# A change to a kernel

A Trainium2 kernel in Tile. Each change is traced through the code before it is run; then its result is given, and at the end why.

## The inputs

From the reference program:

~~~python
D_MODEL = 1024
BATCH = 1
SEQ = 1024
DEPTH = 1
DEC_BATCH = 8
DEC_SEQ = 1
PAST_LEN = 8192
PAGE_SIZE = 128
MIX_WIDTH = 2 * D_MODEL
CONV_CH = MIX_WIDTH // 2
CONV_GROUPS = 16
SHORT_CONV_W = 3
SSM_CH = MIX_WIDTH - CONV_CH
SSM_HEAD_DIM = 64
SSM_HEADS = SSM_CH // SSM_HEAD_DIM
SSM_GROUPS = 2
SSM_STATE = 128
SSM_CONV_W = 4
SSM_CHUNK = 128
XBC_CH = SSM_CH + 2 * SSM_GROUPS * SSM_STATE
IN_COLS = 3 * CONV_CH + SSM_CH + XBC_CH + SSM_HEADS
D_FF = 4 * D_MODEL
ALPHA = (2 * DEPTH) ** 0.25
BETA = (8 * DEPTH) ** -0.25
LN_EPS = 1e-5
RMS_EPS = 1e-5
kernel_name = 'hymba_style_shortconv_mamba2_deepnorm_adaln_step'
_first_inputs = setup_inputs
_narrow_inputs = setup_inputs
~~~

The reference program's inputs, by name, type and shape:

~~~text
x_prompt: float32 [1, 1024, 1024]
x_sample: float32 [8, 1, 1024]
state_conv: float32 [1, 8, 2, 1024]
state_ssm_conv: float32 [1, 8, 3, 1536]
state_ssm: float32 [1, 8, 16, 64, 128]
c_prompt: float32 [1, 1024]
c_sample: float32 [8, 1024]
w_ada: float32 [1, 1024, 6144]
b_ada: float32 [1, 6144]
w_in: float32 [1, 1024, 5648]
conv_w: float32 [1, 3, 1024]
conv_norm_w: float32 [1, 1024]
ssm_conv_w: float32 [1, 4, 1536]
ssm_conv_b: float32 [1, 1536]
dt_bias: float32 [1, 16]
a_log: float32 [1, 16]
d_skip: float32 [1, 16]
ssm_norm_w: float32 [1, 1024]
w_out: float32 [1, 2048, 1024]
ln1_g: float32 [1, 1024]
ln1_b: float32 [1, 1024]
w_up: float32 [1, 1024, 4096]
w_down: float32 [1, 4096, 1024]
ln2_g: float32 [1, 1024]
ln2_b: float32 [1, 1024]
~~~

## The kernel

This version passes the check below. Parts that the changes do not touch are left out, as marked.

~~~python
from contextlib import ExitStack
import numpy as np
import concourse.bacc as bacc
import concourse.bass as bass
import concourse.tile as tile
from concourse import mybir
from concourse.bass_utils import run_bass_kernel_spmd
F32 = mybir.dt.float32
F32R = mybir.dt.float32r
AF = mybir.ActivationFunctionType
ALU = mybir.AluOpType
PSUM = bass.MemoryType.PSUM
DRAM = bass.MemoryType.DRAM
P = 128
D = 1024
TP = 1024
NS = 8
T = TP + NS
NB = 3
BW = T // NB
KD = D // P
HEADS = 16
HD = 64
NST = 128
DFF = 4096
EPS = 1e-5
ALPHA = 2.0 ** 0.25
V_CONVW = 0
V_CNORM = V_CONVW + 24
V_SCW = V_CNORM + 8
V_SCB = V_SCW + 48
V_DSK = V_SCB + 12
V_SNORM = V_DSK + 8
V_G1 = V_SNORM + 8
V_B1 = V_G1 + 8
V_G2 = V_B1 + 8
V_B2 = V_G2 + 8
V_BADA = V_B2 + 8
NV = V_BADA + 48
M_SH1, M_SC1, M_G1, M_SH2, M_SC2, M_G2 = (8 * i for i in range(6))
MMB = 4
SLOTS = {"raw": 2, "whi": 2, "wlo": 2, "G": 2, "xg": 2, "yc": 2}
NFB = 2
NFA = (DFF // P - 6 * NFB) // 4
def blk(ap, lo, hi):
    return ap[:, lo * BW:hi * BW].rearrange("p (b n) -> p b n", n=BW)
def build(tc, ctx, a):
    nc = tc.nc
    dma = nc.sync.dma_start
    act = nc.scalar.activation
    ts = nc.vector.tensor_scalar
    tt = nc.vector.tensor_tensor
    stt = nc.vector.scalar_tensor_tensor
    mm = nc.tensor.matmul
    cp = ctx.enter_context(tc.tile_pool(name="cp", bufs=1))
    sp = ctx.enter_context(tc.tile_pool(name="sp", bufs=1))
    pm = ctx.enter_context(tc.tile_pool(name="pm", bufs=MMB, space=PSUM))
    pq = ctx.enter_context(tc.tile_pool(name="pq", bufs=7 - MMB, space=PSUM))
    dp = ctx.enter_context(tc.tile_pool(name="dp", bufs=1, space=DRAM))
    uid = [0]
    def nm(s):
        uid[0] += 1
        return f"{s}_{uid[0]}"
    def slab(tag, dt=F32):
        return sp.tile([P, T], dt, tag=tag, name=nm(tag), bufs=SLOTS.get(tag, 1))
    def tmp(w=T):
        return sp.tile([P, w], F32, tag="t", name=nm("t"), bufs=4)
    def psm():
        return pm.tile([P, 512], F32, tag="mm", name=nm("mm"))
    def psa():
        return pq.tile([P, 512], F32, tag="ada", name=nm("ada"), bufs=1)
    def pss():
        return pq.tile([P, 512], F32, tag="sm", name=nm("sm"))
    def const(name, shape):
        t = cp.tile(list(shape), F32, tag=name, name=name)
        dma(t, a[name])
        return t
    cs = const("cs", (P, KD, 32))
    vec = const("vec", (P, NV))
    sel = const("sel", (P, 18))
    bada = vec[:, V_BADA:V_BADA + 48]
    for t0 in (M_SC1, M_G1, M_SC2, M_G2):
        nc.vector.tensor_scalar_add(bada[:, t0:t0 + 8], bada[:, t0:t0 + 8], 1.0)
    eps = cp.tile([P, 1], F32, tag="eps", name="eps")
    nc.vector.memset(eps, EPS)
    def after(ins, first):
        tc.add_manual_dep(ins.ins, first.ins.name, mybir.DependencyInfo(
            mybir.DependencyClass.NoSync, mybir.DependencyReason.DATA), reason="table")
    def log_exp_tables():
        return tc.keep_in_program_order(nc.scalar.preload_act_table_set("natural_log_exp_and_others"))
    def rsqrt(y, v, w, tables=None):
        ins = act(y, v, AF.Ln)
        if tables is not None:
            after(ins, tables)
        act(y, y, AF.Exp, scale=-0.5)
        act(w, y, AF.Square)
        stt(w, w, -0.5, v, op0=ALU.mult, op1=ALU.mult)
        stt(y, w, 1.5, y, op0=ALU.add, op1=ALU.mult)
    def vc(base, j):
        return vec[:, base + j:base + j + 1]
    def wsplit(src, w=1024, tags=None):
        def part(tag, dt):
            if tags is None:
                return sp.tile([P, w], dt, tag=tag, name=nm(tag), bufs=2)
            tag = tags["raw whi wlo".split().index(tag)]
            return sp.tile([P, w], dt, tag=tag, name=nm(tag), bufs=SLOTS.get(tag, 1))
        raw = part("raw", F32)
        dma(raw, src)
        hi = part("whi", F32R)
        nc.scalar.copy(hi, raw)
        lo = part("wlo", F32R)
        tt(lo, raw, hi, op=ALU.subtract)
# ... lines 113 to 133 left out
    def prefetch():
        if order:
            name, *ix = order.pop(0)
            tags = ix.pop() if isinstance(ix[-1], tuple) else None
            src = a[name]
            for i in ix:
                src = src[i]
            ahead.append(((name, *ix), wsplit(src, 768 if name == "wdb" else 1024, tags)))
    def weights(*key):
        if not ahead:
            prefetch()
        got, w = ahead.pop(0)
        assert got == key, (got, key)
        prefetch()
        return w
    def split(src, thi, tlo):
        nc.scalar.copy(thi, src)
        tt(tlo, src, thi, op=ALU.subtract)
    def cols(ap, b):
        return ap[:, b * BW:(b + 1) * BW]
    def term(ps, w, x, i, n, b):
        ko, xh, xl = x
        w_h, w_l = (t[:, ko * P:(ko + 1) * P] for t in w)
        for q, (wt, xt) in enumerate(((w_h, xh), (w_h, xl), (w_l, xh))):
            mm(ps[:, :BW], wt, cols(xt, b), start=(i == 0 and q == 0), stop=(i == n - 1 and q == 2))
    def product(w, ks, evac, blocks=range(NB)):
        for b in blocks:
            ps = psm()
            for i, x in enumerate(ks):
                term(ps, w, x, i, len(ks), b)
            evac(b, ps[:, :BW])
            if not quiet[0]:
                next(background, None)
    mod = cp.tile([P, 48, 9], F32, tag="mod", name="mod")
    def ada_part(ps, kp, w):
        for g in range(4):
            k2, half_ = g % 2, g // 2
            c = k2 * 512 + half_ * 256
            mm(ps[32 * g:32 * g + 32, :256], cs[:, 2 * kp + k2, :], w[:, c:c + 256],
               start=(kp == 0), stop=(kp == KD // 2 - 1), tile_position=(0, 32 * g))
    def ada_out(ps, rows):
        sb = sp.tile([P, 256], F32, tag="asb", name=nm("asb"))
        nc.scalar.copy(sb, ps[:, :256])
        pt = pss()
        for q in range(4):
            c = (q % 2) * P
            mm(pt[:, q * 9:(q + 1) * 9], sb[:, c:c + P], sel[:, 9 * (q // 2):9 * (q // 2) + 9], start=True, stop=True)
        pt3 = pt[:, :36].rearrange("p (q c) -> p q c", c=9)
        for q0, q1, r in rows:
            tt(mod[:, r:r + q1 - q0, :], pt3[:, q0:q1, :],
               bada[:, r:r + q1 - q0].unsqueeze(2).to_broadcast([P, q1 - q0, 9]), op=ALU.add)
    def ada_load(n, kp, tag="aw"):
        w = slab(tag)[:, :1024]
        dma(w, a["wada"][n, kp])
        return w
    def ada_later():
        w = ada_load(4, 0)
        for i in range(32):
            yield
            yield
            yield
            n, kp = 4 + i // 4, i % 4
            if kp == 0:
                ps = psa()
            ada_part(ps, kp, w)
            if i < 31:
                w = ada_load(4 + (i + 1) // 4, (i + 1) % 4)
            if kp == 3:
                yield
                ada_out(ps, ((0, 4, (M_G1, M_SH2, M_SC2, M_G2)[(n - 4) // 2] + 4 * (n % 2)),))
    background = ada_later()
    quiet = [True]
    uh = [slab(f"U{2 * j}", F32R) for j in range(KD)]
    ul = [slab(f"U{2 * j + 1}", F32R) for j in range(KD)]
    stage = [f"C{i}" for i in range(4)] + ["yc", "yc", "yt", "st", "G", "G", "xg", "xg", "U14", "U15", "aw", "C0"]
    xin = []
    for q in range(4):
        ps = psa()
        for kp in range(4):
            ada_part(ps, kp, ada_load(q, kp, stage[4 * q + kp]))
        for j in (2 * q, 2 * q + 1):
            x = slab(f"S{j}")
            dma(x, a["xT"][j])
            xin.append(x)
        if q < 2:
            prefetch()
        ada_out(ps, ((0, 2, M_SH1 + 2 * q), (2, 4, M_SC1 + 2 * q)))
        for j in (2 * q, 2 * q + 1):
            x, s, b = xin[j], mod[:, M_SC1 + j], mod[:, M_SH1 + j]
            tt(x[:, TP:], x[:, TP:], s[:, 1:9], op=ALU.mult)
            ts(x[:, :TP], x[:, :TP], s[:, 0:1], b[:, 0:1], op0=ALU.mult, op1=ALU.add)
            tt(x[:, TP:], x[:, TP:], b[:, 1:9], op=ALU.add)
            split(x, uh[j], ul[j])
    wdt = sp.tile([P, KD * 16], F32, tag="cbm", name="wdt")
    dma(wdt, a["wdt"])
    tri = const("tri", (P, P))
    low = const("low", (P, P))
    ident = const("ident", (P, P))
    ones = const("ones", (P, P))
    half = const("half", (P, P))
    id16 = const("id16", (32, 16))
    dtv = const("dtv", (P, 34))
    sct = const("sct", (P, 8 * NS * 2))
    sst = const("sst", (P, 12 * NS * 3))
    ku = [(k, uh[k], ul[k]) for k in range(KD)]
    todo = []
    def project(m, evac):
        product(weights("win", m), ku, evac)
        if todo:
            todo.pop(0)()
    ncp = cp.tile([P, 8, 2], F32, tag="ncp", name="ncp")
    nsp = cp.tile([P, 12, 3], F32, tag="nsp", name="nsp")
    def padded(taps):
        w = taps - 1 + T + NS * taps
        t = tmp(w)
        nc.vector.memset(t[:, 0:taps - 1], 0.0)
        body = t[:, taps - 1:taps - 1 + T]
        tail = t[:, taps - 1 + T:w].rearrange("p (b k) -> p b k", k=taps)
        return t, w, body, tail
    def convolve(t, w, taps, tail, state, wt, out_p, out_s):
        nc.vector.tensor_copy(tail[:, :, 0:taps - 1], state)
        nc.vector.tensor_copy(tail[:, :, taps - 1], t[:, taps - 1 + TP:taps - 1 + T])
        n = w - taps + 1
        r = tmp(n)
        act(r, t[:, 0:n], AF.Copy, scale=wt(0))
        for k in range(1, taps):
            stt(r, t[:, k:k + n], wt(k), r, op0=ALU.mult, op1=ALU.add)
        nc.gpsimd.tensor_copy(out_p, t[:, TP:TP + taps - 1])
        nc.gpsimd.tensor_copy(out_s, tail[:, :, 1:taps])
        first = taps - 1 + T
        nc.vector.tensor_copy(r[:, TP:T], r[:, first:first + NS * taps].rearrange("p (b k) -> p b k", k=taps)[:, :, 0]
                              if first + NS * taps <= n else
                              r[:, first:first + (NS - 1) * taps + 1:taps])
        return r
    sst4 = sst.rearrange("p (i b k) -> p i b k", i=12, k=3)
    sct4 = sct.rearrange("p (i b k) -> p i b k", i=8, k=2)
    def xbc(i, dst):
        t, w, body, tail = padded(4)
        project(32 + i, lambda b, ps: nc.scalar.copy(cols(body, b), ps))
        xbc_conv(i, dst, t, w, tail)
    def xbc_conv(i, dst, t, w, tail):
        r = convolve(t, w, 4, tail, sst4[:, i], lambda k: vc(V_SCW + 12 * k, i), nsp[:, i], sst4[:, i])
        act(dst, r[:, :T], AF.Silu, bias=vc(V_SCB, i))
    bc = [slab(f"C{i}") for i in range(4)]
    xs = [slab(f"S{j}") for j in range(8)]
    pair0 = [(padded(4), weights("win", 40 + i)) for i in range(2)]
    banks = [(i, b, psm() if i == 0 or b == 0 else pss()) for i, b in ((0, 0), (0, 1), (0, 2), (1, 0), (1, 1), (1, 2))]
    for k in range(KD):
        for i, b, ps in banks:
            term(ps, pair0[i][1], ku[k], k, KD, b)
    for i, b, ps in banks:
        nc.scalar.copy(cols(pair0[i][0][2], b), ps[:, :BW])
    quiet[0] = False
    for i in range(2):
        t, w, body, tail = pair0[i][0]
        xbc_conv(8 + i, bc[i], t, w, tail)
    for i in range(2, 4):
        xbc(8 + i, bc[i])
    wdt3 = wdt.rearrange("p (k h) -> p k h", h=16)
    wds = sp.tile([P, KD, 32], F32R, tag="asb", name="wds")
    nc.scalar.copy(wds[:, :, 0:16], wdt3)
    tt(wds[:, :, 16:32], wdt3, wds[:, :, 0:16], op=ALU.subtract)
    dts = tmp()
    for b in range(NB):
        pd = psm()
        for k in range(KD):
            for q, x in enumerate((uh[k], ul[k])):
                mm(pd[:32, :BW], wds[:, k, :], cols(x, b), start=(k == 0 and q == 0), stop=(k == KD - 1 and q == 1))
        nc.scalar.copy(cols(dts[:32], b), pd[:32, :BW])
    NC = TP // P
    DW = NC * HEADS + NS
    def dt_rows(dst, src, bias):
        tt(dst, src[0], bias, op=ALU.add)
        tt(dst, dst, src[1], op=ALU.add)
    def small(tag, w=DW, dt=F32, p=P):
        return cp.tile([p, w], dt, tag=tag, name=tag)
    dt0 = small("dt0")
    nc.vector.memset(dt0, 0.0)
    dta = small("dta")
    dds = cp.tile([16, 2 * NS], F32, tag="dds", name="dds")
    acs = small("acs", 128)
    acd = dp.tile([P, P], F32, tag="acd", name="acd")
    e1d = dp.tile([2, NC * 8, P], F32, tag="e1d", name="e1d")
    e2, e3 = small("e2", 128), small("e3", 128)
    ddx = cp.tile([P, 8, 16], F32, tag="ddx", name="ddx")
    bcd = dp.tile([NS, 512], F32, tag="bcd", name="bcd")
    def dt_start():
        pt = pss()
        for c in range(NC):
            nc.tensor.transpose(pt[:, c * 32:(c + 1) * 32], dts[:32, c * P:(c + 1) * P], ident[:32, :32])
        p4 = pt[:, :256].rearrange("p (c q h) -> p c q h", q=2, h=16)
        dt_rows(dt0[:, :128].rearrange("p (c h) -> p c h", h=16), (p4[:, :, 0], p4[:, :, 1]),
                dtv[:, 0:16].unsqueeze(1).to_broadcast([P, NC, 16]))
        mm(pt[:16, 256:264], id16, dts[:32, TP:T], start=True, stop=True)
        tt(dt0[:16, 128:136], pt[:16, 256:264], dtv[:16, 32:33].to_broadcast([16, NS]), op=ALU.add)
        softplus()
        act(dtv, dtv, AF.Exp)
        stt(dta[:, :128].rearrange("p (c h) -> p c h", h=16), dt0[:, :128].rearrange("p (c h) -> p c h", h=16), -1.0,
            dtv[:, 16:32].unsqueeze(1).to_broadcast([P, NC, 16]), op0=ALU.mult, op1=ALU.mult)
        nc.vector.tensor_copy(dds[:, 0:NS], dt0[:16, 128:136])
        stt(dds[:, NS:], dt0[:16, 128:136], -1.0, dtv[:16, 33:34].to_broadcast([16, NS]), op0=ALU.mult, op1=ALU.mult)
        act(dds[:, NS:], dds[:, NS:], AF.Exp)
# ... lines 336 to 339 left out
        for dst, w in ((e2, low), (e3, ones)):
# ... lines 341 to 345 left out
        rows = tmp(2 * P)
# ... lines 347 to 353 left out
        pt = pss()
# ... lines 355 to 360 left out
        sel = tmp()
# ... lines 362 to 369 left out
        act(dt1, dt1, AF.Exp, scale=-1.0)
        ts(dt2, dt1, 2.0, None, op0=ALU.add)
        nc.vector.reciprocal(dt2, dt2)
        tt(dt1, dt1, dt2, op=ALU.mult)
        tt(dt2, dt1, dt1, op=ALU.mult)
# ... lines 375 to 379 left out
        tt(dt3, dt3, dt1, op=ALU.mult)
        ts(dt0, dt0, 0.0, None, op0=ALU.max)
        stt(dt0, dt3, 2.0, dt0, op0=ALU.mult, op1=ALU.add)
    wide = {}
    def sample_step(j):
        g = j // 4
        if j % 4 == 0:
            for i, nme in ((g, "b"), (2 + g, "c")):
                wide[nme] = sp.tile([P, NS, P], F32, tag="G", name=nm("G"), bufs=2)
                dma(wide[nme], bcd[:, i * P:(i + 1) * P].partition_broadcast(P))
        s0, w0 = (sp.tile([P, NS, NST], F32, tag="xg", name=nm("xg"), bufs=2) for _ in range(2))
        dma(s0, a["ssm"][j])
        xdt = sp.tile([P, NS], F32, tag="xdt", name=nm("xdt"))
# ... lines 393 to 397 left out
        ptt(s0, s0, w0, op=ALU.add)
# ... lines 399 to 401 left out
    def sample_end(j, x, w0):
        ys = sp.tile([P, NS], F32, tag="ys", name=nm("ys"))
        nc.vector.tensor_reduce(ys, w0, axis=mybir.AxisListType.X, op=ALU.add)
        stt(x, x, vc(V_DSK, j), ys, op0=ALU.mult, op1=ALU.add)
    dt_start()
    pending = []
    def sample(j):
        if j < 8:
            got = sample_step(j)
        if pending:
            sample_end(*pending.pop())
        if j < 8:
            pending.append((j, *got))
# ... lines 415 to 417 left out
    st = sp.tile([P, D], F32, tag="st", name="st")
    def heads(ap, c, g):
        return ap[:, c * 16 + 8 * g:c * 16 + 8 * g + 8].unsqueeze(2).to_broadcast([P, 8, HD])
    def hview(ap):
        return ap.rearrange("p (h d) -> p h d", d=HD)
    def ssd_pre(c):
        sl = slice(c * P, (c + 1) * P)
        xg = [sp.tile([P, 2, 512], F32, tag="xg", name=nm("xg"), bufs=2) for _ in range(2)]
# ... lines 426 to 428 left out
        cbm = sp.tile([P, 2, P], F32, tag="cbm", name=nm("cbm"))
# ... lines 430 to 433 left out
        bt = sp.tile([P, 2 * P], F32, tag="bt", name=nm("bt"))
        nc.scalar.copy(bt, pb[:, :2 * P])
        Gs = []
        for g in range(2):
            G = sp.tile([P, 8, P], F32, tag="G", name=nm("G"), bufs=2)
# ... lines 439 to 450 left out
        yt = sp.tile([P, 8, P], F32, tag="yt", name=nm("yt"))
# ... lines 452 to 485 left out
    def ssd_end(c, yt):
        sl = slice(c * P, (c + 1) * P)
        for j in range(8):
            x = xs[j][:, sl]
            stt(x, x, vc(V_DSK, j), yt[:, j], op0=ALU.mult, op1=ALU.add)
    ycd = [dp.tile([P, T], F32, tag=f"ycd{j}", name=f"ycd{j}") for j in range(8)]
    def stat(dst, w, src, n, b0=0, b1=NB):
        for b in range(b0, b1):
            c = slice(b * BW, (b + 1) * BW)
            pn = pss()
            mm(pn[:, :BW], w, src[:, c], start=True, stop=True)
            act(dst[:, c], pn[:, :BW], AF.Identity, bias=eps, scale=1.0 / n)
    def gated(j):
        gc = tmp()
        project(8 + j, lambda b, ps: nc.scalar.copy(cols(gc, b), ps))
        t, w, body, tail = padded(3)
        project(16 + j, lambda b, ps: tt(cols(body, b), ps, cols(gc, b), op=ALU.mult))
        r = convolve(t, w, 3, tail, sct4[:, j], lambda k: vc(V_CONVW + 8 * k, j), ncp[:, j], sct4[:, j])
        y = slab("yc")
        project(j, lambda b, ps: tt(cols(y, b), ps, cols(r, b), op=ALU.mult))
        return y
    def gated_norm(j, y):
        sq = tmp()
        act(sq, y, AF.Square)
        stat(sq, half, sq, HD)
        rs = tmp()
        rsqrt(rs, sq, tmp(), tables)
        stt(y, y, vc(V_CNORM, j), rs, op0=ALU.mult, op1=ALU.mult)
        dma(ycd[j], y)
    tables = log_exp_tables()
    y = gated(0)
# ... lines 517 to 532 left out
    def pair(tags):
        return [slab(t, F32R) for t in tags]
    kc = []
    def conv_operand(k):
        y = tmp()
        dma(y, ycd[k])
        h, l = pair(early[k] if k < 4 else (f"U{2 * k}", f"U{2 * k + 1}"))
        split(y, h, l)
        kc.append((k, h, l))
    for g in range(2):
        for j in range(4 * g, 4 * g + 4):
            sz = tmp()
            project(24 + j, lambda b, ps: act(cols(sz, b), ps, AF.Silu))
            if 2 <= j < 6:
                conv_operand(j - 2)
            tt(xs[j], xs[j], sz, op=ALU.mult)
            if j % 4 == 0:
                acc = slab("yc")
                act(acc, xs[j], AF.Square)
            else:
                act(sz, xs[j], AF.Square)
                nc.gpsimd.tensor_tensor(acc, acc, sz, op=ALU.add)
        if g:
            for k in range(4, 8):
                conv_operand(k)
        stat(acc, ones, acc, 512)
        rs = tmp()
        rsqrt(rs, acc, tmp(), log_exp_tables())
        for j in range(4 * g, 4 * g + 4):
            stt(xs[j], xs[j], vc(V_SNORM, j), rs, op0=ALU.mult, op1=ALU.mult)
    for _ in background:
        pass
    quiet[0] = True
    x1 = [slab(f"U{m}") for m in range(8)]
    def gate_add(dst, ps, row, m, b):
        lo, hi = b * BW, min((b + 1) * BW, TP)
        stt(dst[:, lo:hi], ps[:, :hi - lo], mod[:, row + m, 0:1], dst[:, lo:hi], op0=ALU.mult, op1=ALU.add)
        if b == NB - 1:
            gs = sp.tile([P, NS], F32, tag="gs", name=nm("gs"))
            tt(gs, ps[:, hi - lo:], mod[:, row + m, 1:9], op=ALU.mult)
            tt(dst[:, TP:T], dst[:, TP:T], gs, op=ALU.add)
    for m in range(8):
        dma(x1[m], a["xT"][m])
        act(x1[m], x1[m], AF.Copy, scale=ALPHA)
        product(weights("wout", 0, m), kc, lambda b, ps: gate_add(x1[m], ps, M_G1, m, b))
    ks = []
    for k in range(8):
        h, l = pair(("yc", "yc") if k == 0 else early[k - 1] if k < 5 else (f"U{2 * k - 2}", f"U{2 * k - 1}"))
        split(xs[k], h, l)
        ks.append((k, h, l))
    class Norm:
        def __init__(self, x, tags):
            self.x = x
            self.base, self.s, self.q = [slab(t) for t in tags]
        def add(self, m, b0, b1):
            c = slice(b0 * BW, b1 * BW)
            x = self.x[m]
            if m == 0:
                self.total(self.base, (x,), P, b0, b1)
            tt(x[:, c], x[:, c], self.base[:, c], op=ALU.subtract)
            if m == 0:
                act(self.q[:, c], x[:, c], AF.Square)
                return
            w = tmp()
            act(w[:, c], x[:, c], AF.Square)
            if m == 7:
                self.last = w
                return
            nc.gpsimd.tensor_tensor(self.q[:, c], self.q[:, c], w[:, c], op=ALU.add)
            tt(self.s[:, c], (self.s if m > 1 else self.x[0])[:, c], x[:, c], op=ALU.add)
        def total(self, dst, srcs, n, b0, b1, bias=None):
            for b in range(b0, b1):
                c = slice(b * BW, (b + 1) * BW)
                pn = pss()
                for i, src in enumerate(srcs):
                    mm(pn[:, :BW], ones, src[:, c], start=(i == 0), stop=(i == len(srcs) - 1))
                if bias is None:
                    act(dst[:, c], pn[:, :BW], AF.Copy, scale=1.0 / n)
                else:
                    act(dst[:, c], pn[:, :BW], AF.Identity, scale=1.0 / n, bias=bias)
        def finish(self, b0, b1):
            c = slice(b0 * BW, b1 * BW)
            self.total(self.base, (self.s, self.x[7]), D, b0, b1)
            self.total(self.q, (self.q, self.last), D, b0, b1, eps)
            w = self.s
            act(w[:, c], self.base[:, c], AF.Square)
            tt(w[:, c], self.q[:, c], w[:, c], op=ALU.subtract)
            rsqrt(self.q[:, c], w[:, c], tmp()[:, c])
        def apply(self, m, b0, b1):
            c = slice(b0 * BW, b1 * BW)
            x = self.x[m]
            tt(x[:, c], x[:, c], self.base[:, c], op=ALU.subtract)
            tt(x[:, c], x[:, c], self.q[:, c], op=ALU.mult)
    va = mod[:, M_SC2:M_SC2 + 8, :]
    vb = mod[:, M_SH2:M_SH2 + 8, :]
    vw = tmp(72).rearrange("p (k c) -> p k c", c=9)
    g1b = vec[:, V_G1:V_G1 + 8].unsqueeze(2).to_broadcast([P, 8, 9])
    b1b = vec[:, V_B1:V_B1 + 8].unsqueeze(2).to_broadcast([P, 8, 9])
    tt(vw, va, b1b, op=ALU.mult)
    tt(vb, vb, vw, op=ALU.add)
    tt(va, va, g1b, op=ALU.mult)
    agb = cp.tile([P, 16], F32, tag="agb", name="agb")
    ts(agb, vec[:, V_G1:V_G1 + 16], ALPHA, None, op0=ALU.mult)
    ln1 = Norm(x1, ("st", "U14", "U15"))
    vh = [h for _, h, _ in ks]
    vl = [l for _, _, l in ks]
    def normed(k, b):
        c = slice(b * BW, (b + 1) * BW)
        cpr = slice(b * BW, min((b + 1) * BW, TP))
        ln1.apply(k, b, b + 1)
        v = tmp()
        act(v[:, cpr], x1[k][:, cpr], AF.Identity, scale=va[:, k, 0:1], bias=vb[:, k, 0:1])
        if b == NB - 1:
            tt(v[:, TP:], x1[k][:, TP:], va[:, k, 1:9], op=ALU.mult)
            tt(v[:, TP:], v[:, TP:], vb[:, k, 1:9], op=ALU.add)
        split(v[:, c], vh[k][:, c], vl[k][:, c])
    def rescale(k, b):
        c = slice(b * BW, (b + 1) * BW)
        act(x1[k][:, c], x1[k][:, c], AF.Identity, scale=agb[:, k:k + 1], bias=agb[:, 8 + k:9 + k])
    wo = {}
    for b in range(NB):
        for m in range(8):
            if b == 0 or m % 2:
                wo[m] = weights("wout", 1, m)
            product(wo[m], ks, lambda b, ps: gate_add(x1[m], ps, M_G1, m, b), (b,))
            ln1.add(m, b, b + 1)
            if b:
                normed(m, b - 1)
                rescale(m, b - 1)
        ln1.finish(b, b + 1)
    for k in range(8):
        normed(k, NB - 1)
    for k in range(8):
        rescale(k, NB - 1)
    kv = [(k, vh[k], vl[k]) for k in range(8)]
    ht = [("S0", "S1"), ("S2", "S3"), ("S4", "S5"), ("S6", "S7"), ("U14", "U15"), ("yt", "st")]
    hn = 0
    def hidden_start(i):
        nonlocal hn
        h, l = pair(ht[hn % len(ht)])
        hn += 1
        r = tmp()
        def evac(b, ps):
            x = cols(r, b)
            act(x, ps, AF.Relu)
            tt(x, x, x, op=ALU.mult)
            split(x, cols(h, b), cols(l, b))
        return weights("wup", i), evac, (h, l)
    def hidden(i):
        w, evac, hl = hidden_start(i)
        product(w, kv, evac)
        return hl
    for f in range(NFA):
        kh = []
        if f == 0:
            two = [hidden_start(i) for i in range(2)]
            for b in range(NB):
                for w, evac, _ in two:
                    product(w, kv, evac, (b,))
            kh = [t[2] for t in two]
        kh += [hidden(4 * f + i) for i in range(len(kh), 4)]
        for mp in range(4):
            w = weights("wda", f, mp)
# ... lines 696 to 698 left out
    for f in range(NFB):
        kh = [hidden(4 * NFA + 6 * f + i) for i in range(6)]
        kf = [(i, h, l) for i, (h, l) in enumerate(kh)]
        if f < NFB - 1:
            for m in range(8):
                product(weights("wdb", f, m), kf, lambda b, ps: gate_add(x1[m], ps, M_G2, m, b))
            continue
        ln2 = Norm(x1, ("xg", "xg", "yc"))
        def output(m, b):
            c = slice(b * BW, (b + 1) * BW)
            ln2.apply(m, b, b + 1)
            if b == NB - 1 and m % 2:
                ts(x1[m][:, c], x1[m][:, c], vc(V_G2, m), vc(V_B2, m), op0=ALU.mult, op1=ALU.add)
            else:
                act(x1[m][:, c], x1[m][:, c], AF.Identity, scale=vc(V_G2, m), bias=vc(V_B2, m))
            dma(a["o_y"][m, :, c], x1[m][:, c])
        wd = []
        for b in range(NB):
            for m in range(8):
                if b == 0:
                    wd.append(weights("wdb", f, m))
                product(wd[m], kf, lambda b, ps: gate_add(x1[m], ps, M_G2, m, b), (b,))
                ln2.add(m, b, b + 1)
                if b:
                    output(m, b - 1)
            ln2.finish(b, b + 1)
        for m in range(8):
            output(m, NB - 1)
_OUT = {
    "o_y": (8, P, T),
    "o_ncp": (P, 8, 2),
    "o_ncs": (P, 8, NS, 2),
# ... lines 731 to 735 left out
def kernel(**inputs):
    g = {k: np.asarray(v) for k, v in inputs.items()}
    c_ = np.ascontiguousarray
    f32 = np.float32
    def cols(v):
        return v.reshape(-1, P).T
    a = {}
    a["xT"] = c_(np.concatenate([g["x_prompt"][0], g["x_sample"][:, 0]], 0).T).reshape(KD, P, T)
    cc = np.concatenate([g["c_prompt"], g["c_sample"]], 0)
    a["cs"] = np.zeros((P, KD, 32), f32)
    a["cs"][:, :, :9] = cc.reshape(9, KD, P).transpose(2, 1, 0)
    r = np.arange(P)[:, None]
    a["sel"] = ((r % 32 == np.arange(18) % 9) & (r // 64 == np.arange(18) // 9)).astype(f32)
    wa = g["w_ada"][0]
    order = []
    for q in range(4):
        order.append(np.concatenate([wa[:, 256 * q:256 * q + 256], wa[:, D + 256 * q:D + 256 * q + 256]], 1))
    for n in range(4, 12):
        order.append(wa[:, 512 * n:512 * n + 512])
# ... lines 755 to 769 left out
    row = np.concatenate([g["dt_bias"][0], g["a_log"][0]])
    both = np.stack([g["dt_bias"][0], g["a_log"][0]], 1)
    a["dtv"] = c_(np.concatenate([np.broadcast_to(row, (P, 32)), np.tile(both, (8, 1))], 1))
# ... lines 773 to 781 left out
    a["id16"] = np.tile(np.eye(16, dtype=f32), (2, 1))
    nc = bacc.Bacc("TRN2", target_bir_lowering=False, num_devices=1)
    aps = {n: nc.dram_tensor("in_" + n, v.shape, F32, kind="ExternalInput").ap() for n, v in a.items()}
    for n, s in _OUT.items():
        aps[n] = nc.dram_tensor(n, s, F32, kind="ExternalOutput").ap()
# ... lines 787 to 802 left out
~~~

## The check

Each version is built for the chip and then run in the instruction-level simulator with its race detector on. The run must end, and the outputs must be finite and agree with the reference within bounds. A version can fail by a data race, a semaphore race, a deadlock, NaN or inf, wrong values, a read of memory that it has not written, or a refusal by the build. The simulator fills memory that was never written with NaN and refuses most reads of bytes that still belong to an earlier tile. Tile gives a tile its slot at its first write; tiles of one tag take their slots in the order in which the code first writes them, while other ready work may be reordered; a deadlock over slots is found when the kernel is built. The race detector takes semaphore waits and drains, with what follows from them, as order. Queue order serves between TensorE's matmuls and transposes, except in the row-tile case below; on another engine it does not order a compute instruction's write after an earlier compute instruction's read, whatever the distance. It also counts as data races, when nothing orders them, two engines on one PSUM bank and 32-partition quadrant, reads included; two matmuls from different row tiles of one tiling mode into one bank and quadrant; and two Pool instructions in which different Q7 cores both read or both write the same 16 partitions, the cores being counted from each operand's start partition. A wait on an engine's compute instruction covers its earlier compute instructions. Most reads of SBUF or PSUM bytes last written under another tensor's name are refused, padding included.

## Change 1, to the kernel above

~~~diff
--- before.py
+++ after.py
@@ -42,8 +42,11 @@
 SLOTS = {"raw": 2, "whi": 2, "wlo": 2, "G": 2, "xg": 2, "yc": 2}
 NFB = 2
 NFA = (DFF // P - 6 * NFB) // 4
-def blk(ap, lo, hi):
-    return ap[:, lo * BW:hi * BW].rearrange("p (b n) -> p b n", n=BW)
+BLOCKS = [(b * BW, (b + 1) * BW) for b in range(NB)]
+LATER = [BLOCKS[2], BLOCKS[0], BLOCKS[1]]
+LAST = LATER[:2] + [(BW, 2 * BW - 128), (2 * BW - 128, 2 * BW)]
+def cols(ap, b):
+    return ap[:, b[0]:b[1]]
 def build(tc, ctx, a):
     nc = tc.nc
     dma = nc.sync.dma_start
@@ -63,8 +66,8 @@
         return f"{s}_{uid[0]}"
     def slab(tag, dt=F32):
         return sp.tile([P, T], dt, tag=tag, name=nm(tag), bufs=SLOTS.get(tag, 1))
-    def tmp(w=T):
-        return sp.tile([P, w], F32, tag="t", name=nm("t"), bufs=4)
+    def tmp(w=T, dt=F32):
+        return sp.tile([P, w], dt, tag="t", name=nm("t"), bufs=5)
     def psm():
         return pm.tile([P, 512], F32, tag="mm", name=nm("mm"))
     def psa():
@@ -77,7 +80,7 @@
         return t
     cs = const("cs", (P, KD, 32))
     vec = const("vec", (P, NV))
-    sel = const("sel", (P, 18))
+    ident = const("ident", (P, P))
     bada = vec[:, V_BADA:V_BADA + 48]
     for t0 in (M_SC1, M_G1, M_SC2, M_G2):
         nc.vector.tensor_scalar_add(bada[:, t0:t0 + 8], bada[:, t0:t0 + 8], 1.0)
@@ -149,19 +152,17 @@
     def split(src, thi, tlo):
         nc.scalar.copy(thi, src)
         tt(tlo, src, thi, op=ALU.subtract)
-    def cols(ap, b):
-        return ap[:, b * BW:(b + 1) * BW]
     def term(ps, w, x, i, n, b):
         ko, xh, xl = x
         w_h, w_l = (t[:, ko * P:(ko + 1) * P] for t in w)
         for q, (wt, xt) in enumerate(((w_h, xh), (w_h, xl), (w_l, xh))):
-            mm(ps[:, :BW], wt, cols(xt, b), start=(i == 0 and q == 0), stop=(i == n - 1 and q == 2))
-    def product(w, ks, evac, blocks=range(NB)):
+            mm(ps[:, :b[1] - b[0]], wt, cols(xt, b), start=(i == 0 and q == 0), stop=(i == n - 1 and q == 2))
+    def product(w, ks, evac, blocks=BLOCKS):
         for b in blocks:
             ps = psm()
             for i, x in enumerate(ks):
                 term(ps, w, x, i, len(ks), b)
-            evac(b, ps[:, :BW])
+            evac(b, ps[:, :b[1] - b[0]])
             if not quiet[0]:
                 next(background, None)
     mod = cp.tile([P, 48, 9], F32, tag="mod", name="mod")
@@ -174,16 +175,16 @@
     def ada_out(ps, rows):
         sb = sp.tile([P, 256], F32, tag="asb", name=nm("asb"))
         nc.scalar.copy(sb, ps[:, :256])
-        pt = pss()
         for q in range(4):
-            c = (q % 2) * P
-            mm(pt[:, q * 9:(q + 1) * 9], sb[:, c:c + P], sel[:, 9 * (q // 2):9 * (q // 2) + 9], start=True, stop=True)
-        pt3 = pt[:, :36].rearrange("p (q c) -> p q c", c=9)
+            h, c = slice(64 * (q // 2), 64 * (q // 2) + 64), slice((q % 2) * P, (q % 2) * P + P)
+            nc.tensor.transpose(ps[:, 256 + 64 * q:320 + 64 * q], sb[h, c], ident[h, h])
+        pt = ps[:, 256:].rearrange("p (q g c) -> p q g c", q=4, g=2)
         for q0, q1, r in rows:
-            tt(mod[:, r:r + q1 - q0, :], pt3[:, q0:q1, :],
-               bada[:, r:r + q1 - q0].unsqueeze(2).to_broadcast([P, q1 - q0, 9]), op=ALU.add)
+            m = mod[:, r:r + q1 - q0, :]
+            tt(m, pt[:, q0:q1, 0, :9], bada[:, r:r + q1 - q0].unsqueeze(2).to_broadcast([P, q1 - q0, 9]), op=ALU.add)
+            tt(m, m, pt[:, q0:q1, 1, :9], op=ALU.add)
     def ada_load(n, kp, tag="aw"):
-        w = slab(tag)[:, :1024]
+        w = slab(tag)[:, :1024] if tag != "aw" else sp.tile([P, 1024], F32, tag=tag, name=nm(tag))
         dma(w, a["wada"][n, kp])
         return w
     def ada_later():
@@ -203,10 +204,19 @@
                 ada_out(ps, ((0, 4, (M_G1, M_SH2, M_SC2, M_G2)[(n - 4) // 2] + 4 * (n % 2)),))
     background = ada_later()
     quiet = [True]
+    def padded(taps):
+        w = taps - 1 + T + NS * taps
+        t = tmp(w)
+        nc.vector.memset(t[:, 0:taps - 1], 0.0)
+        body = t[:, taps - 1:taps - 1 + T]
+        tail = t[:, taps - 1 + T:w].rearrange("p (b k) -> p b k", k=taps)
+        return t, w, body, tail
     uh = [slab(f"U{2 * j}", F32R) for j in range(KD)]
     ul = [slab(f"U{2 * j + 1}", F32R) for j in range(KD)]
     stage = [f"C{i}" for i in range(4)] + ["yc", "yc", "yt", "st", "G", "G", "xg", "xg", "U14", "U15", "aw", "C0"]
     xin = []
+    pair0 = [padded(4) for i in range(2)]
+    banks = [(i, b, psm() if i == 0 or not b[0] else pss()) for i in range(2) for b in BLOCKS]
     for q in range(4):
         ps = psa()
         for kp in range(4):
@@ -228,9 +238,11 @@
     dma(wdt, a["wdt"])
     tri = const("tri", (P, P))
     low = const("low", (P, P))
-    ident = const("ident", (P, P))
     ones = const("ones", (P, P))
-    half = const("half", (P, P))
+    half32 = tmp(P)
+    dma(half32, a["half"])
+    half = cp.tile([P, P], F32R, tag="half", name="half")
+    nc.scalar.copy(half, half32)
     id16 = const("id16", (32, 16))
     dtv = const("dtv", (P, 34))
     sct = const("sct", (P, 8 * NS * 2))
@@ -243,13 +255,6 @@
             todo.pop(0)()
     ncp = cp.tile([P, 8, 2], F32, tag="ncp", name="ncp")
     nsp = cp.tile([P, 12, 3], F32, tag="nsp", name="nsp")
-    def padded(taps):
-        w = taps - 1 + T + NS * taps
-        t = tmp(w)
-        nc.vector.memset(t[:, 0:taps - 1], 0.0)
-        body = t[:, taps - 1:taps - 1 + T]
-        tail = t[:, taps - 1 + T:w].rearrange("p (b k) -> p b k", k=taps)
-        return t, w, body, tail
     def convolve(t, w, taps, tail, state, wt, out_p, out_s):
         nc.vector.tensor_copy(tail[:, :, 0:taps - 1], state)
         nc.vector.tensor_copy(tail[:, :, taps - 1], t[:, taps - 1 + TP:taps - 1 + T])
@@ -276,16 +281,15 @@
         act(dst, r[:, :T], AF.Silu, bias=vc(V_SCB, i))
     bc = [slab(f"C{i}") for i in range(4)]
     xs = [slab(f"S{j}") for j in range(8)]
-    pair0 = [(padded(4), weights("win", 40 + i)) for i in range(2)]
-    banks = [(i, b, psm() if i == 0 or b == 0 else pss()) for i, b in ((0, 0), (0, 1), (0, 2), (1, 0), (1, 1), (1, 2))]
+    w0 = [weights("win", 40 + i) for i in range(2)]
     for k in range(KD):
         for i, b, ps in banks:
-            term(ps, pair0[i][1], ku[k], k, KD, b)
+            term(ps, w0[i], ku[k], k, KD, b)
     for i, b, ps in banks:
-        nc.scalar.copy(cols(pair0[i][0][2], b), ps[:, :BW])
+        nc.scalar.copy(cols(pair0[i][2], b), ps[:, :BW])
     quiet[0] = False
     for i in range(2):
-        t, w, body, tail = pair0[i][0]
+        t, w, body, tail = pair0[i]
         xbc_conv(8 + i, bc[i], t, w, tail)
     for i in range(2, 4):
         xbc(8 + i, bc[i])
@@ -294,7 +298,7 @@
     nc.scalar.copy(wds[:, :, 0:16], wdt3)
     tt(wds[:, :, 16:32], wdt3, wds[:, :, 0:16], op=ALU.subtract)
     dts = tmp()
-    for b in range(NB):
+    for b in BLOCKS:
         pd = psm()
         for k in range(KD):
             for q, x in enumerate((uh[k], ul[k])):
@@ -307,9 +311,9 @@
         tt(dst, dst, src[1], op=ALU.add)
     def small(tag, w=DW, dt=F32, p=P):
         return cp.tile([p, w], dt, tag=tag, name=tag)
+    dta = None
     dt0 = small("dt0")
     nc.vector.memset(dt0, 0.0)
-    dta = small("dta")
     dds = cp.tile([16, 2 * NS], F32, tag="dds", name="dds")
     acs = small("acs", 128)
     acd = dp.tile([P, P], F32, tag="acd", name="acd")
@@ -318,6 +322,8 @@
     ddx = cp.tile([P, 8, 16], F32, tag="ddx", name="ddx")
     bcd = dp.tile([NS, 512], F32, tag="bcd", name="bcd")
     def dt_start():
+        nonlocal dta
+        dta = tmp(DW)
         pt = pss()
         for c in range(NC):
             nc.tensor.transpose(pt[:, c * 32:(c + 1) * 32], dts[:32, c * P:(c + 1) * P], ident[:32, :32])
@@ -489,12 +495,12 @@
             x = xs[j][:, sl]
             stt(x, x, vc(V_DSK, j), yt[:, j], op0=ALU.mult, op1=ALU.add)
     ycd = [dp.tile([P, T], F32, tag=f"ycd{j}", name=f"ycd{j}") for j in range(8)]
-    def stat(dst, w, src, n, b0=0, b1=NB):
-        for b in range(b0, b1):
-            c = slice(b * BW, (b + 1) * BW)
+    def stat(dst, w, srcs, n):
+        for b in BLOCKS:
             pn = pss()
-            mm(pn[:, :BW], w, src[:, c], start=True, stop=True)
-            act(dst[:, c], pn[:, :BW], AF.Identity, bias=eps, scale=1.0 / n)
+            for i, src in enumerate(srcs):
+                mm(pn[:, :BW], w, cols(src, b), start=(i == 0), stop=(i == len(srcs) - 1))
+            act(cols(dst, b), pn[:, :BW], AF.Identity, bias=eps, scale=1.0 / n)
     def gated(j):
         gc = tmp()
         project(8 + j, lambda b, ps: nc.scalar.copy(cols(gc, b), ps))
@@ -507,7 +513,9 @@
     def gated_norm(j, y):
         sq = tmp()
         act(sq, y, AF.Square)
-        stat(sq, half, sq, HD)
+        parts = tmp(dt=F32R), tmp(dt=F32R)
+        split(sq, *parts)
+        stat(sq, half, parts, HD)
         rs = tmp()
         rsqrt(rs, sq, tmp(), tables)
         stt(y, y, vc(V_CNORM, j), rs, op0=ALU.mult, op1=ALU.mult)
@@ -539,6 +547,7 @@
         h, l = pair(early[k] if k < 4 else (f"U{2 * k}", f"U{2 * k + 1}"))
         split(y, h, l)
         kc.append((k, h, l))
+    sums = []
     for g in range(2):
         for j in range(4 * g, 4 * g + 4):
             sz = tmp()
@@ -552,22 +561,24 @@
             else:
                 act(sz, xs[j], AF.Square)
                 nc.gpsimd.tensor_tensor(acc, acc, sz, op=ALU.add)
-        if g:
-            for k in range(4, 8):
-                conv_operand(k)
-        stat(acc, ones, acc, 512)
-        rs = tmp()
-        rsqrt(rs, acc, tmp(), log_exp_tables())
-        for j in range(4 * g, 4 * g + 4):
-            stt(xs[j], xs[j], vc(V_SNORM, j), rs, op0=ALU.mult, op1=ALU.mult)
+        sums.append(acc)
+    for k in range(4, 8):
+        conv_operand(k)
     for _ in background:
         pass
     quiet[0] = True
     x1 = [slab(f"U{m}") for m in range(8)]
+    def group_norm(g):
+        acc = sums[g]
+        stat(acc, ones, (acc,), 512)
+        rs = tmp()
+        rsqrt(rs, acc, tmp(), tables)
+        for j in range(4 * g, 4 * g + 4):
+            stt(xs[j], xs[j], vc(V_SNORM, j), rs, op0=ALU.mult, op1=ALU.mult)
     def gate_add(dst, ps, row, m, b):
-        lo, hi = b * BW, min((b + 1) * BW, TP)
+        lo, hi = b[0], min(b[1], TP)
         stt(dst[:, lo:hi], ps[:, :hi - lo], mod[:, row + m, 0:1], dst[:, lo:hi], op0=ALU.mult, op1=ALU.add)
-        if b == NB - 1:
+        if b[1] > TP:
             gs = sp.tile([P, NS], F32, tag="gs", name=nm("gs"))
             tt(gs, ps[:, hi - lo:], mod[:, row + m, 1:9], op=ALU.mult)
             tt(dst[:, TP:T], dst[:, TP:T], gs, op=ALU.add)
@@ -575,6 +586,10 @@
         dma(x1[m], a["xT"][m])
         act(x1[m], x1[m], AF.Copy, scale=ALPHA)
         product(weights("wout", 0, m), kc, lambda b, ps: gate_add(x1[m], ps, M_G1, m, b))
+        if m == 0:
+            tables = log_exp_tables()
+            group_norm(0)
+            group_norm(1)
     ks = []
     for k in range(8):
         h, l = pair(("yc", "yc") if k == 0 else early[k - 1] if k < 5 else (f"U{2 * k - 2}", f"U{2 * k - 1}"))
@@ -584,45 +599,52 @@
         def __init__(self, x, tags):
             self.x = x
             self.base, self.s, self.q = [slab(t) for t in tags]
-        def add(self, m, b0, b1):
-            c = slice(b0 * BW, b1 * BW)
-            x = self.x[m]
+        def add(self, m, b, last):
+            x, q, s = cols(self.x[m], b), cols(self.q, b), cols(self.s, b)
             if m == 0:
-                self.total(self.base, (x,), P, b0, b1)
-            tt(x[:, c], x[:, c], self.base[:, c], op=ALU.subtract)
+                self.total(self.base, (x,), P, b)
+            self.shift(m, b)
             if m == 0:
-                act(self.q[:, c], x[:, c], AF.Square)
+                act(q, x, AF.Square)
                 return
-            w = tmp()
-            act(w[:, c], x[:, c], AF.Square)
-            if m == 7:
-                self.last = w
+            w = cols(tmp(), b)
+            act(w, x, AF.Square)
+            if m == 7 and last:
+                self.rest = (x,), (w,)
                 return
-            nc.gpsimd.tensor_tensor(self.q[:, c], self.q[:, c], w[:, c], op=ALU.add)
-            tt(self.s[:, c], (self.s if m > 1 else self.x[0])[:, c], x[:, c], op=ALU.add)
-        def total(self, dst, srcs, n, b0, b1, bias=None):
-            for b in range(b0, b1):
-                c = slice(b * BW, (b + 1) * BW)
-                pn = pss()
-                for i, src in enumerate(srcs):
-                    mm(pn[:, :BW], ones, src[:, c], start=(i == 0), stop=(i == len(srcs) - 1))
-                if bias is None:
-                    act(dst[:, c], pn[:, :BW], AF.Copy, scale=1.0 / n)
-                else:
-                    act(dst[:, c], pn[:, :BW], AF.Identity, scale=1.0 / n, bias=bias)
-        def finish(self, b0, b1):
-            c = slice(b0 * BW, b1 * BW)
-            self.total(self.base, (self.s, self.x[7]), D, b0, b1)
-            self.total(self.q, (self.q, self.last), D, b0, b1, eps)
-            w = self.s
-            act(w[:, c], self.base[:, c], AF.Square)
-            tt(w[:, c], self.q[:, c], w[:, c], op=ALU.subtract)
-            rsqrt(self.q[:, c], w[:, c], tmp()[:, c])
-        def apply(self, m, b0, b1):
-            c = slice(b0 * BW, b1 * BW)
-            x = self.x[m]
-            tt(x[:, c], x[:, c], self.base[:, c], op=ALU.subtract)
-            tt(x[:, c], x[:, c], self.q[:, c], op=ALU.mult)
+            nc.gpsimd.tensor_tensor(q, q, w, op=ALU.add)
+            tt(s, s if m > 1 else cols(self.x[0], b), x, op=ALU.add)
+            self.rest = (), ()
+        def total(self, dst, srcs, n, b, bias=None):
+            pn = pss()[:, :b[1] - b[0]]
+            for i, src in enumerate(srcs):
+                mm(pn, ones, src, start=(i == 0), stop=(i == len(srcs) - 1))
+            if bias is None:
+                act(cols(dst, b), pn, AF.Copy, scale=1.0 / n)
+            else:
+                act(cols(dst, b), pn, AF.Identity, scale=1.0 / n, bias=bias)
+        def shift(self, m, b):
+            x = cols(self.x[m], b)
+            tt(x, x, cols(self.base, b), op=ALU.subtract)
+        def scale(self, m, b):
+            x = cols(self.x[m], b)
+            tt(x, x, cols(self.q, b), op=ALU.mult)
+        def finish(self, b, between=((), ())):
+            base, s, q = cols(self.base, b), cols(self.s, b), cols(self.q, b)
+            self.total(self.base, (s, *self.rest[0]), D, b)
+            act(s, base, AF.Square)
+            self.total(self.q, (q, *self.rest[1]), D, b, eps)
+            tt(s, q, s, op=ALU.subtract)
+            w = cols(tmp(), b)
+            act(q, s, AF.Ln)
+            act(q, q, AF.Exp, scale=-0.5)
+            act(w, q, AF.Square)
+            for m in between[0]:
+                self.shift(m, b)
+            stt(w, w, -0.5, s, op0=ALU.mult, op1=ALU.mult)
+            for m in between[1]:
+                self.shift(m, b)
+            stt(q, w, 1.5, q, op0=ALU.add, op1=ALU.mult)
     va = mod[:, M_SC2:M_SC2 + 8, :]
     vb = mod[:, M_SH2:M_SH2 + 8, :]
     vw = tmp(72).rearrange("p (k c) -> p k c", c=9)
@@ -636,34 +658,48 @@
     ln1 = Norm(x1, ("st", "U14", "U15"))
     vh = [h for _, h, _ in ks]
     vl = [l for _, _, l in ks]
+    def modulate(k, b):
+        v = tmp()
+        lo, hi = b[0], min(b[1], TP)
+        act(v[:, lo:hi], x1[k][:, lo:hi], AF.Identity, scale=va[:, k, 0:1], bias=vb[:, k, 0:1])
+        if b[1] > TP:
+            tt(v[:, TP:T], x1[k][:, TP:T], va[:, k, 1:9], op=ALU.mult)
+            tt(v[:, TP:T], v[:, TP:T], vb[:, k, 1:9], op=ALU.add)
+        return cols(v, b)
     def normed(k, b):
-        c = slice(b * BW, (b + 1) * BW)
-        cpr = slice(b * BW, min((b + 1) * BW, TP))
-        ln1.apply(k, b, b + 1)
-        v = tmp()
-        act(v[:, cpr], x1[k][:, cpr], AF.Identity, scale=va[:, k, 0:1], bias=vb[:, k, 0:1])
-        if b == NB - 1:
-            tt(v[:, TP:], x1[k][:, TP:], va[:, k, 1:9], op=ALU.mult)
-            tt(v[:, TP:], v[:, TP:], vb[:, k, 1:9], op=ALU.add)
-        split(v[:, c], vh[k][:, c], vl[k][:, c])
+        ln1.shift(k, b)
+        ln1.scale(k, b)
+        split(modulate(k, b), cols(vh[k], b), cols(vl[k], b))
     def rescale(k, b):
-        c = slice(b * BW, (b + 1) * BW)
-        act(x1[k][:, c], x1[k][:, c], AF.Identity, scale=agb[:, k:k + 1], bias=agb[:, 8 + k:9 + k])
+        x = cols(x1[k], b)
+        act(x, x, AF.Identity, scale=agb[:, k:k + 1], bias=agb[:, 8 + k:9 + k])
     wo = {}
-    for b in range(NB):
+    for i, b in enumerate(LATER):
         for m in range(8):
-            if b == 0 or m % 2:
+            if i == 0 or m % 2:
                 wo[m] = weights("wout", 1, m)
             product(wo[m], ks, lambda b, ps: gate_add(x1[m], ps, M_G1, m, b), (b,))
-            ln1.add(m, b, b + 1)
-            if b:
-                normed(m, b - 1)
-                rescale(m, b - 1)
-        ln1.finish(b, b + 1)
+            ln1.add(m, b, i == NB - 1)
+            if i:
+                normed(m, LATER[i - 1])
+                rescale(m, LATER[i - 1])
+        if i < NB - 1:
+            ln1.finish(b)
+    with tc.manual_schedule(engines={mybir.EngineType.DVE, mybir.EngineType.Activation}):
+        ln1.finish(b, (range(4), (4, 5)))
+        v = {}
+        for k in range(10):
+            if k + 6 < 8:
+                ln1.shift(k + 6, b)
+            if k < 8:
+                ln1.scale(k, b)
+                v[k] = modulate(k, b)
+            if 1 <= k <= 8:
+                nc.scalar.copy(cols(vh[k - 1], b), v[k - 1])
+            if k >= 2:
+                tt(cols(vl[k - 2], b), v[k - 2], cols(vh[k - 2], b), op=ALU.subtract)
     for k in range(8):
-        normed(k, NB - 1)
-    for k in range(8):
-        rescale(k, NB - 1)
+        rescale(k, b)
     kv = [(k, vh[k], vl[k]) for k in range(8)]
     ht = [("S0", "S1"), ("S2", "S3"), ("S4", "S5"), ("S6", "S7"), ("U14", "U15"), ("yt", "st")]
     hn = 0
@@ -686,7 +722,7 @@
         kh = []
         if f == 0:
             two = [hidden_start(i) for i in range(2)]
-            for b in range(NB):
+            for b in LATER:
                 for w, evac, _ in two:
                     product(w, kv, evac, (b,))
             kh = [t[2] for t in two]
@@ -705,25 +741,35 @@
             continue
         ln2 = Norm(x1, ("xg", "xg", "yc"))
         def output(m, b):
-            c = slice(b * BW, (b + 1) * BW)
-            ln2.apply(m, b, b + 1)
-            if b == NB - 1 and m % 2:
-                ts(x1[m][:, c], x1[m][:, c], vc(V_G2, m), vc(V_B2, m), op0=ALU.mult, op1=ALU.add)
-            else:
-                act(x1[m][:, c], x1[m][:, c], AF.Identity, scale=vc(V_G2, m), bias=vc(V_B2, m))
-            dma(a["o_y"][m, :, c], x1[m][:, c])
+            x = cols(x1[m], b)
+            ln2.shift(m, b)
+            ln2.scale(m, b)
+            act(x, x, AF.Identity, scale=vc(V_G2, m), bias=vc(V_B2, m))
+            dma(a["o_y"][m, :, b[0]:b[1]], x)
         wd = []
-        for b in range(NB):
+        for i, b in enumerate(LAST):
             for m in range(8):
-                if b == 0:
+                if i == 0:
                     wd.append(weights("wdb", f, m))
                 product(wd[m], kf, lambda b, ps: gate_add(x1[m], ps, M_G2, m, b), (b,))
-                ln2.add(m, b, b + 1)
-                if b:
-                    output(m, b - 1)
-            ln2.finish(b, b + 1)
-        for m in range(8):
-            output(m, NB - 1)
+                ln2.add(m, b, i == len(LAST) - 1)
+                if i:
+                    output(m, LAST[i - 1])
+            if i < len(LAST) - 1:
+                ln2.finish(b)
+        w = b[1] - b[0]
+        y = tmp(8 * w).rearrange("p (m c) -> p m c", m=8)
+        with tc.manual_schedule(engines={mybir.EngineType.DVE, mybir.EngineType.Activation}):
+            ln2.finish(b, (range(4), range(4, 8)))
+            for m in range(8):
+                x = cols(x1[m], b)
+                ln2.scale(m, b)
+                if m % 2:
+                    ts(y[:, m], x, vc(V_G2, m), vc(V_B2, m), op0=ALU.mult, op1=ALU.add)
+                else:
+                    act(y[:, m], x, AF.Identity, scale=vc(V_G2, m), bias=vc(V_B2, m))
+                if m % 4 == 3:
+                    dma(a["o_y"][m - 3:m + 1, :, b[0]:b[1]].rearrange("m p c -> p m c"), y[:, m - 3:m + 1])
 _OUT = {
     "o_y": (8, P, T),
     "o_ncp": (P, 8, 2),
@@ -744,8 +790,6 @@
     cc = np.concatenate([g["c_prompt"], g["c_sample"]], 0)
     a["cs"] = np.zeros((P, KD, 32), f32)
     a["cs"][:, :, :9] = cc.reshape(9, KD, P).transpose(2, 1, 0)
-    r = np.arange(P)[:, None]
-    a["sel"] = ((r % 32 == np.arange(18) % 9) & (r // 64 == np.arange(18) // 9)).astype(f32)
     wa = g["w_ada"][0]
     order = []
     for q in range(4):
~~~

### Trace

1. Hunks in order.
- `BLOCKS` = (0,344), (344,688), (688,1032); `LATER` = blocks 2, 0, 1; `LAST` = (688,1032), (0,344), (344,560), (560,688); `cols` takes a range.
- `tmp`: tag "t" goes from 4 to 5 slots and gains a dtype.
- `ident` is loaded early; `sel` is removed.
- `term`/`product` use the width `b[1]-b[0]`.
- `ada_out`: four transposes into columns 256..511 of `ps` (tag "ada") replace four matmuls into `pss()`; two adds per row group.
- `ada_load`: tag "aw" shrinks to 1024 columns.
- `padded`, `pair0` and `banks` are created before the `q` loop.
- `half` becomes F32R through `half32` (tag "t").
- `dta` moves to tag "t".
- `stat` takes several sources; `gated_norm` splits `sq` into two F32R tiles.
- The group norm moves behind `wout` m = 0; `sums` holds two "yc" tiles.
- `Norm`, `normed`, the block orders and two `manual_schedule` tails; host `sel` is removed.

2. Pools. `pq` has `bufs=7 - MMB` = 3 for "sm", while `psa` has `bufs=1`. Every `psa()` tile is `[P, 512]` fp32, which is 2048 bytes per partition: one bank. The total is 4 + 3 + 1 = 8 banks, unchanged.

3. What `ada_part` leaves in `ps`. For g = 0..3 it writes `ps[32g:32g+32, :256]`, with k2 = g % 2 and half_ = g // 2. Partitions 0..63 hold output half 0 (k2 = 0, 1); partitions 64..127 hold half 1. All 128 partitions × 256 columns are written, so `nc.scalar.copy(sb, ps[:, :256])` reads written data.

4. The four transposes by hand.
- q = 0: h = 0:64, c = 0:128, output `ps[:, 256:320]`
- q = 1: h = 0:64, c = 128:256, output `ps[:, 320:384]`
- q = 2: h = 64:128, c = 0:128, output `ps[:, 384:448]`
- q = 3: h = 64:128, c = 128:256, output `ps[:, 448:512]`

The input `sb[h, c]` is [64, 128], the output is [128, 64], and `ident[h, h]` is a 64 × 64 identity starting on the same partition as the data. The shapes agree, and column 511 is the last of the bank.

5. Are the values right? `pt` splits 256 columns as q = 4, g = 2, c = 32. Column g·32 + c of block q is partition 64·(q//2) + 32g + c of `sb`. The old `sel` summed rows with r % 32 == c and r // 64 == q // 2, the same two rows. The two `tt` lines add `bada`, then the g = 1 part. Each takes one PSUM input. All of columns 256..511 are written before the reads. The arithmetic matches.

6. Do the transposes share a bank across row tiles? The Trainium skill, "TensorE: Matmul & The Clock Gate", states that a transpose is a matmul and that the row of its tile position follows the start partition of the SBUF operands. q = 0, 1 have 64 contraction rows from partition 0, which is row tile 0. q = 2, 3 have 64 rows from partition 64, which is row tile 64. Both have the same 64 × 128 tile shape. All four outputs are `ps[:, ...]` on 128 partitions, so they cover all four quadrants of the single "ada" bank. The old code contracted over all 128 partitions of `sb` with `sel`, one row tile throughout.

7. Is q = 2 ordered after q = 1? All four wait on the ScalarE copy into `sb`, which is met before q = 0 issues. The loop body holds only `nc.tensor.transpose`; no other engine touches `ps` between them, as the `tt` reads come after the loop. The output columns are disjoint (320:384 and 384:448), so there is no data dependency between the two. Tile gives two TensorE instructions in one PSUM tile queue order only, and the check does not accept queue order across row tiles. The Trainium skill, "PSUM — Partial Sum Buffer", states that different row tiles may not access one bank at the same time, that software must synchronise them, and that two such writes into one bank × quadrant raise the collision error. No printed line puts a semaphore wait or a drain between q = 1 and q = 2. This is a data race in PSUM, reached in the first `ada_out`, at q-loop trip 0, and again in all 12 calls.

8. Could the build stop first on slots of "t" (5 slots)? The memsets in `padded(4)` give both `pair0` tiles a slot at the start. `half32` takes a third and is freed by `nc.scalar.copy(half, half32)`. `convolve` takes `r` while both are live: at most 4. `dts`, `dta`, `rows` and `sel` take slots of "t" too. In `gated_norm`, `sq`, two `parts`, `rs` and the `rsqrt` scratch make 5, and `parts` are freed after the `stat` matmuls. The last read of `dta` and the interleaving with `gated` lie in left-out lines (dt_sums, softplus, ssd_pre, ssd_main, lines 517 to 532), so that count cannot be finished.

9. `banks` created early. The tiles are three `psm()` for i = 0, one for i = 1 with `b[0]` = 0, and two `pss()`: the same assignment as before. Slots come at the first write, in the `term` loop after the `q` loop. `ada_out` no longer takes "sm". No cycle forms.

10. "yc" (2 slots). `sums[0]` and `sums[1]` fill both until `group_norm`, at m = 0 of `wout`. The next "yc" tiles are `pair(("yc", "yc"))` in the `ks` loop, later in the code. `tables` is rebound in `build` before `group_norm(0)` reads it. `group_norm` rescales `xs` before `split(xs[k], ...)`.

11. SBUF. One more "t" slot is (3 + 1032 + 32)·4 = 4268 bytes; `dta` (544), `sel` (72) and 32 bytes of "aw" go away. The total needs left-out allocations and cannot be formed. The final `tmp(8 * w)` is 1024 columns, inside the slot.

12. F32R `half`. It is written by a ScalarE copy under its own name, and `parts` by `split`, so both matmul operands are F32R. The group call uses `ones` and `acc`, both F32.

13. `Norm`. With `last` false, m = 7 is added into `q` and `s`, and `rest` is empty. With `last` true it enters through `rest`. In the `ln1` tail, `between` shifts 0..5 and the loop shifts 6 and 7 at k = 0, 1, before `scale(6)` and `scale(7)`. `v[k]` is freed at trip k + 2, so three are live. In the `ln2` tail all eight are shifted in `finish`. `LAST` covers 0..1032 without gaps. The weight fetch `i == 0 or m % 2` keeps its order. `normed` overwrites block `LATER[i-1]` of `vh`, which later products no longer read.

14. Weighing. The cross-row-tile writes of steps 6 and 7 occur on every schedule and at the start of the run. A refusal for space or a slot deadlock would come earlier, at build, but neither follows from the printed lines. The forecast is a data race on the "ada" bank between the q = 1 and q = 2 transposes of the first `ada_out`.

Verdict before the run: it fails with a data race (chance of passing: 7 in 100).

### Result

The version failed with a data race.

~~~text
PsumBankConflict: PSUM bank conflict (core 0): PE WRITE(ada_25_108) and the earlier PE WRITE(ada_25_108) both use PSUM bank 7, partitions 0-31, and nothing orders them: the earlier instruction is PE instruction #18 and engine PE is only synchronized with PE instructions through #16. PSUM collision: two Tensor Engine matmuls from different row tiles (stationary operands at SBUF partitions 0 and 64, tiling mode 64x128) write the same PSUM bank quadrant (partitions 0-127 and 0-127) without ordering. The PE array runs different row tiles of one tiling mode concurrently; on trn2 this is NRT error 1004 (PSUM_COLLISION) at 4 or more fp32 columns per matmul and silently wrong sums at 1-2 columns.
Prior Instruction I-146 :  PE Matmult out=[dt.float32@ada_25_108_set+320:[[512, 128], [1, 64]]] in=[dt.float32@ident_73_set:[[128, 64], [1, 64]], dt.float32@asb_35_143_set+128:[[256, 64], [1, 128]]] start_tensor_calc=True stop_tensor_calc=True is_transpose=True tile_size=(64, 128) tile_position=(0, 0) 
Current Instruction I-147 :  PE Matmult out=[dt.float32@ada_25_108_set+384:[[512, 128], [1, 64]]] in=[dt.float32@ident_73_set+8256:[[128, 64], [1, 64]], dt.float32@asb_35_143_set+16384:[[256, 64], [1, 128]]] start_tensor_calc=True stop_tensor_calc=True is_transpose=True tile_size=(64, 128) tile_position=(64, 0) 
~~~

## Trying a fix

Steps 6 and 7 found this: I-146 writes `ada_25_108` at +320 from row tile 0, I-147 at +384 from row tile 64, both 64x128 in bank 7. One row tile for all four blocks supplies the missing order and keeps the output layout and `pt` view.

~~~diff
--- before.py
+++ after.py
@@ -178,5 +178,5 @@
         for q in range(4):
             h, c = slice(64 * (q // 2), 64 * (q // 2) + 64), slice((q % 2) * P, (q % 2) * P + P)
-            nc.tensor.transpose(ps[:, 256 + 64 * q:320 + 64 * q], sb[h, c], ident[h, h])
+            mm(ps[:, 256 + 64 * q:320 + 64 * q], sb[:, c], ident[:, h], start=True, stop=True)
         pt = ps[:, 256:].rearrange("p (q g c) -> p q g c", q=4, g=2)
         for q0, q1, r in rows:
~~~

Each matmul contracts all 128 partitions, so its row tile is the same and queue order serves. Columns `h` of `ident` select partitions `h` of `sb`, giving the same 64 columns per block; every `start` overwrites disjoint columns, and the saved 256 columns are already in `sb`. No tile or slot is added. What remains is a hidden fault later in the run, behind the race that ended it. That risk is moderate. Chance of passing: 77 in 100.

The patched version passed the check.

The pass confirms that one row tile for the four writes removes the race and keeps the values; that build and run also found no slot deadlock, lack of space or second fault. The patched version was not run on a chip. The patch cures the fault without an added wait. It gives up the transpose mode and the two row tiles, while `sel` and the "sm" tile stay out of `ada_out`. All 12 calls share the patched line.

## Why change 1 failed

The rule stands in the message and in the Trainium skill, "PSUM — Partial Sum Buffer": different row tiles of one tiling mode may not write one bank × quadrant without synchronisation, and disjoint columns do not help. Before the change, the `sel` matmuls of `ada_out` contracted over all 128 partitions of `sb`, in one row tile, where queue order serves. A chip would be harmed: at 64 fp32 columns, overlap gives error 1004 (not run).

The trace in hindsight. Steps 6 and 7 decided it: they named the q = 1 and q = 2 transposes, row tiles 0 and 64, and columns 320:384 and 384:448, as the message prints them. The count of 12 calls (4 + 8) holds.

Steps 8 and 11 rested on left-out lines. The message names a bank and PE instructions of a run, so the build accepted this version: there was no slot deadlock on tag "t" and no refusal for SBUF space. The trace named no second fault, and the patched version, with the same tiles and slots, passed.

To carry over. When a change slices the partitions of a transpose's or matmul's SBUF operands, read the row tile from each start partition and check whether two row tiles of one tiling mode write one PSUM bank and quadrant with only queue order between them; disjoint columns do not protect them.
